# A change to a kernel

A Trainium2 kernel in Tile for eight cores. Each change is traced through the code before it is run; then its result is given, and at the end why.

## The inputs

From the reference program:

~~~python
D_MODEL = 1024
BATCH = 1
SEQ = 2048
DEPTH = 1
D_RNN = D_MODEL
RNN_BLOCKS = 16
RNN_BLOCK = D_RNN // RNN_BLOCKS
CONV_WIDTH = 4
LRU_C = 8.0
N_HEADS = 8
HEAD_DIM = D_MODEL // (2 * N_HEADS)
V_DIM = 2 * HEAD_DIM
D_QK = N_HEADS * 2 * HEAD_DIM
D_ATTN = N_HEADS * V_DIM
Q_BLOCK = 128
SPLIT_SIZES = (D_RNN, D_RNN, D_QK, D_QK, D_ATTN, D_ATTN, 2 * D_MODEL)
D_IN_TOTAL = sum(SPLIT_SIZES)
NORM_EPS = 1e-6
kernel_name = "hawk_diffattn_gated_parallel_block"
_first_inputs = setup_float32
_narrow_inputs = setup_float32
~~~

The reference program's inputs, by name, type and shape, before any split over the cores:

~~~text
x: bfloat16 [1, 2048, 1024]
pre_g: bfloat16 [1, 1024]
post_g: bfloat16 [1, 1024]
w_in: bfloat16 [1, 1024, 8192]
conv_w: bfloat16 [1, 4, 1024]
conv_b: bfloat16 [1, 1024]
lru_wa: bfloat16 [1, 16, 64, 64]
lru_ba: bfloat16 [1, 16, 64]
lru_wx: bfloat16 [1, 16, 64, 64]
lru_bx: bfloat16 [1, 16, 64]
lru_a: bfloat16 [1, 1024]
attn_lq1: bfloat16 [1, 64]
attn_lk1: bfloat16 [1, 64]
attn_lq2: bfloat16 [1, 64]
attn_lk2: bfloat16 [1, 64]
subln_g: bfloat16 [1, 128]
w_br_rnn: bfloat16 [1, 1024, 1024]
w_br_attn: bfloat16 [1, 1024, 1024]
w_out: bfloat16 [1, 1024, 1024]
~~~

## The kernel

This version passes the check below.

~~~python
import concourse.bass as bass
import concourse.tile as tile
from concourse import mybir
from concourse.kernels.custom_comms.mesh import tile_mesh_alltoall_device
from concourse.replica_groups import get_cc_xor_peer_info
ALL = ("core_a", "core_b", "hbm")
F32 = mybir.dt.float32
BF = mybir.dt.bfloat16
ACT = mybir.ActivationFunctionType
ALU = mybir.AluOpType
AX = mybir.AxisListType
GROUPS = [list(range(8))]
EPS = 1e-6
LAM_INIT = 0.2
BOUND = 64.0
THR = (BOUND * 8.0) ** 2
def input_shard_spec():
    return {
        "conv_w": (None, None, ALL),
        "conv_b": (None, ALL),
        "lru_wa": (None, ALL, None, None),
        "lru_wx": (None, ALL, None, None),
        "lru_ba": (None, ALL, None),
        "lru_bx": (None, ALL, None),
        "lru_a": (None, ALL),
    }
def kernel(tc, ins, outs):
    nc = tc.nc
    out = outs[0]
    pid = nc.sync.partition_id()
    V, S, G, T = nc.vector, nc.scalar, nc.gpsimd, nc.tensor
    from contextlib import ExitStack
    with ExitStack() as st:
        cst = st.enter_context(tc.tile_pool(name="cst", bufs=1))
        big = st.enter_context(tc.tile_pool(name="big", bufs=1))
        ov = st.enter_context(tc.tile_pool(name="ov", bufs=1))
        wk = st.enter_context(tc.tile_pool(name="wk", bufs=2))
        sm = st.enter_context(tc.tile_pool(name="sm", bufs=4))
        pp = st.enter_context(tc.tile_pool(name="pp", bufs=2, space=bass.MemoryType.PSUM))
        ps_s = st.enter_context(tc.tile_pool(name="pss", bufs=4, space=bass.MemoryType.PSUM))
        ps_o = st.enter_context(tc.tile_pool(name="pso", bufs=2, space=bass.MemoryType.PSUM))
        ET = mybir.EngineType
        man = ExitStack()
        man.enter_context(tc.manual_schedule(engines={ET.PE, ET.SP, ET.Pool}))
        PIECES = ((0, 0, 2), (0, 2, 4), (0, 4, 8), (1, 0, 4), (1, 4, 8))
        ugs = [ov.tile([128, 8, t1 - t0, 128], BF, name=f"ug{p}{t0}", offset=p * 16384 + t0 * 2048) for p, t0, t1 in PIECES]
        def ug(p, t):
            for (pp_, t0, t1), tile_ in zip(PIECES, ugs):
                if pp_ == p and t0 <= t < t1:
                    return tile_[:, :, t - t0, :]
        wgm = ov.tile([128, 8, 2048], BF, name="wgm", offset=32768)
        wA = ov.tile([128, 8, 6, 128], BF, name="wA", offset=81920)
        xo = big.tile([128, 2, 1024], BF, name="xo")
        for p in range(2):
            nc.sync.dma_start(out=xo[:, p, :], in_=ins["x"][0, bass.ds(pid * 128 + p * 1024, 128), :])
        wv = ins["w_in"].rearrange("o (t p) f -> p (o t) f", p=128)
        def load_wA(part):
            return nc.sync.dma_start(out=wA[:, :, part, :], in_=wv[:, :, bass.ds(pid * 128 + part * 1024, 128)])
        def load_wgm(c):
            c0, c1 = c
            return nc.sync.dma_start(out=wgm[:, :, c0:c1], in_=wv[:, :, 6144 + c0:6144 + c1])
        load_wgm((0, 256))
        load_wA(2)
        load_wA(3)
        wg = cst.tile([128, 2, 128], BF, name="wg")
        V.memset(wg[0:64, :, 64:128], 0.0)
        V.memset(wg[64:128, :, 0:64], 0.0)
        for i, n in enumerate(("lru_wa", "lru_wx")):
            for g in range(2):
                nc.sync.dma_start(out=wg[g * 64:(g + 1) * 64, i, g * 64:(g + 1) * 64], in_=ins[n][0, g])
        lam_in = cst.tile([128, 4, 64], BF, name="lam_in")
        for i, n in enumerate(("attn_lq1", "attn_lk1", "attn_lq2", "attn_lk2")):
            nc.sync.dma_start(out=lam_in[:, i, :], in_=ins[n][0, :].partition_broadcast(128))
        prg = cst.tile([8, 128], BF, name="prg")
        S.dma_start(out=prg[:], in_=ins["pre_g"][0].rearrange("(t p) -> t p", p=128))
        prm = cst.tile([17, 128], BF, name="prm")
        S.dma_start(out=prm[0:4, :], in_=ins["conv_w"][0])
        S.dma_start(out=prm[4:5, :], in_=ins["conv_b"][:, :])
        S.dma_start(out=prm[5:6, :], in_=ins["lru_ba"][0].rearrange("g j -> (g j)").unsqueeze(0))
        ident = cst.tile([128, 128], BF, name="ident")
        G.memset(ident[:], 1.0)
        G.affine_select(out=ident[:], in_=ident[:], pattern=[[-1, 128]], compare_op=ALU.is_equal, fill=0.0, base=0, channel_multiplier=1)
        mhalf = cst.tile([128, 8], F32, name="mhalf")
        G.memset(mhalf[:], -0.5)
        for r0, src in ((6, ins["lru_bx"][0].rearrange("g j -> (g j)").unsqueeze(0)), (7, ins["lru_a"][:, :]),
                        (8, ins["subln_g"][:, :]), (9, ins["post_g"][0].rearrange("(t p) -> t p", p=128))):
            G.dma_start(out=prm[r0:r0 + src.shape[0], :], in_=src)
        def rsqrt(dst, src, n):
            G.tensor_tensor(dst, src, mhalf[:, 0:n], ALU.pow)
        qz = big.tile([128, 2048], BF, name="qz")
        kz = big.tile([128, 2048], BF, name="kz")
        lo, hi = slice(0, 64), slice(64, 128)
        uo = big.tile([128, 2, 8, 128], BF, name="uo")
        gcol = cst.tile([128, 8], F32, name="gcol")
        ppr = pp.tile([128, 8], BF, tag="p", name="ppr")
        T.transpose(ppr[:], prg[:], ident[0:8, 0:8])
        V.tensor_copy(gcol[:], ppr[:])
        uns = []
        for p in range(2):
            ss = sm.tile([128, 2], F32, tag="ss", name="ss")
            sq = wk.tile([128, 512], BF, tag="xc", name="sq", bufs=1)
            S.activation(sq[:], xo[:, p, 0:512], ACT.Square, accum_out=ss[:, 0:1])
            sq2 = wk.tile([128, 512], BF, tag="th", name="sq2", bufs=1)
            V.scalar_tensor_tensor(sq2[:], xo[:, p, 512:1024], 1.0, xo[:, p, 512:1024], ALU.mult, ALU.mult, accum_out=ss[:, 1:2])
            ms = sm.tile([128, 1], F32, tag="ms", name="ms")
            V.tensor_scalar(ms[:], ss[:, 0:1], ss[:, 1:2], 1024.0 * EPS, ALU.add, ALU.add)
            rs = sm.tile([128, 1], F32, tag="rs", name="rs")
            rsqrt(rs[:], ms[:], 1)
            un = wk.tile([128, 1024], BF, tag="un", name="un")
            for h in range(2):
                V.tensor_scalar(un[:, h * 512:(h + 1) * 512], xo[:, p, h * 512:(h + 1) * 512], rs[:], 32.0, ALU.mult, ALU.mult)
            uns.append(un)
        with tc.collective(replica_groups=GROUPS, shared_outs=[t_[:] for t_ in ugs], sems=len(PIECES), stream="u") as cc:
            incs = []
            for k, (p, t0, t1) in enumerate(PIECES):
                pt = ps_s.tile([128, t1 - t0, 128], BF, tag="s", name="pt")
                for t in range(t0, t1):
                    T.transpose(pt[:, t - t0, :], uns[p][:, t * 128:(t + 1) * 128], ident[:])
                V.tensor_tensor(uo[:, p, t0:t1, :], pt[:], gcol[:, t0:t1].unsqueeze(2).to_broadcast([128, t1 - t0, 128]), ALU.mult)
                incs.append(cc.remote_dma_broadcast_einops(
                    ugs[k][:].rearrange("p r t k -> p r (t k)"), uo[:, p, t0:t1, :].rearrange("p t k -> p (t k)"),
                    remote_sem=cc.sems[k], repeat="R p f -> S p R f"))
            trig = cc.last_trigger.ins.name
            for k in range(len(PIECES)):
                cc.wait_inc(cc.sems[k], incs[k], acquire=[ugs[k][:]])
        late = []
        for f, arg in ((load_wA, 4), (load_wA, 5), (load_wA, 0), (load_wA, 1), (load_wgm, (256, 1024)), (load_wgm, (1024, 2048))):
            ld = f(arg)
            if not late:
                tc.add_manual_dep(ld.ins, trig, mybir.DependencyInfo(mybir.DependencyClass.Sync, mybir.DependencyReason.DATA), reason="loads after the sends")
            late.append(ld)
        xq = cst.tile([64, 2, 1024], BF, name="xq")
        uq = big.tile([128, 8, 2, 64], BF, name="uq")
        for q in range(2):
            nc.sync.dma_start(out=xq[:, q, :], in_=ins["x"][0, bass.ds(pid * 64 + 1024 + q * 512, 64), :])
            for h in range(2):
                nc.sync.dma_start(out=uq[:, h * 4:h * 4 + 4, q, :], in_=ugs[3 + h][:, bass.ds(pid // 2 + q * 4, 1), :, bass.ds(pid % 2 * 64, 64)].squeeze(1))
        post_b = cst.tile([128, 1024], BF, name="post_b")
        nc.sync.dma_start(out=post_b[:], in_=ins["post_g"][0, :].partition_broadcast(128))
        zb = cst.tile([128, 1], F32, name="zb")
        G.memset(zb[:], 0.0)
        osl = big.tile([128, 16, 128], BF, name="osl")
        G.memset(osl[:], 0.0)
        bones = cst.tile([128, 2], BF, name="bones")
        G.memset(bones[:], 0.0)
        G.memset(bones[0:64, 0:1], 1.0)
        G.memset(bones[64:128, 1:2], 1.0)
        onec = cst.tile([128, 1], BF, name="onec")
        G.memset(onec[:], 1.0)
        xr = big.tile([128, 3 + 2048], BF, name="xr")
        G.memset(xr[:, 0:3], 0.0)
        va = big.tile([128, 16, 129], BF, name="va")
        G.memset(va[:, :, 128:129], 1.0)
        prmf = cst.tile([128, 17], F32, name="prmf")
        ppr = pp.tile([128, 17], BF, tag="p", name="ppr")
        T.transpose(ppr[:], prm[:], ident[0:17, 0:17])
        V.tensor_copy(prmf[:], ppr[:])
        hb = cst.tile([128, 2], F32, name="hb")
        V.tensor_scalar(hb[:], prmf[:, 5:7], 0.5, None, ALU.mult)
        cwf = prmf[:, 0:4]
        ab = cst.tile([128, 4], F32, name="ab")
        S.activation(ab[:, 0:1], prmf[:, 7:8], ACT.Abs)
        S.activation(ab[:, 0:1], ab[:, 0:1], ACT.Exp, scale=-1.0)
        S.activation(ab[:, 0:1], ab[:, 0:1], ACT.Ln, bias=1.0)
        V.tensor_scalar(ab[:, 1:2], prmf[:, 7:8], -1.0, 0.0, ALU.mult, ALU.max)
        V.tensor_tensor(ab[:, 2:3], ab[:, 0:1], ab[:, 1:2], ALU.add)
        sp4 = cst.tile([128, 2], F32, name="sp4")
        V.tensor_scalar(sp4[:, 0:1], ab[:, 2:3], 4.0, None, ALU.mult)
        V.tensor_scalar(sp4[:, 1:2], ab[:, 2:3], -4.0, None, ALU.mult)
        subf = cst.tile([128, 1], F32, name="subf")
        V.tensor_scalar(subf[:], prmf[:, 8:9], (1.0 - LAM_INIT) * 0.5, None, ALU.mult)
        pg32 = cst.tile([128, 8], F32, name="pg32")
        V.tensor_scalar(pg32[:], prmf[:, 9:17], 32.0, None, ALU.mult)
        gt = big.tile([128, 2, 8, 256], BF, name="gt")
        W = {"later": lambda k, fn: fn()}
        def gm_unit(u):
            ps = pp.tile([128, 2, 256], F32, tag="p", name="ps")
            for j in range(2):
                col = (u * 2 + j) * 128
                for t in range(8):
                    T.matmul(ps[:, j, 0:128], wgm[:, t, col:col + 128], uo[:, 0, t, :], start=t == 0, stop=t == 7)
                for t in range(8):
                    T.matmul(ps[:, j, 128:256], wgm[:, t, col:col + 128], uq[:, t, :, :], start=t == 0, stop=t == 7)
                if j == 0:
                    yield
            tg = wk.tile([128, 2, 256], BF, tag="tg", name="tg", bufs=1)
            S.activation(tg[:], ps[:], ACT.Tanh, scale=0.5)
            d = (u % 4) * 2
            def evac():
                V.tensor_scalar(gt[:, u // 4, d:d + 2, :], tg[:], 0.5, 0.5, ALU.mult, ALU.add)
            W["later"](1, evac)
            yield
        def gm_half(u, p):
            ps = pp.tile([128, 2, 128], F32, tag="p", name="ps")
            for j in range(2):
                col = (u * 2 + j) * 128
                for t in range(8):
                    rhs = uo[:, 0, t, :] if p == 0 else uq[:, t, :, :]
                    T.matmul(ps[:, j, :], wgm[:, t, col:col + 128], rhs, start=t == 0, stop=t == 7)
            tg = wk.tile([128, 2, 128], BF, tag="tg", name="tg", bufs=1)
            S.activation(tg[:], ps[:], ACT.Tanh, scale=0.5)
            d = (u % 4) * 2
            def evac():
                V.tensor_scalar(gt[:, u // 4, d:d + 2, p * 128:p * 128 + 128], tg[:], 0.5, 0.5, ALU.mult, ALU.add)
            W["later"](1, evac)
        gm_half(0, 0)
        def mm(ps, part, c, ts):
            for t in ts:
                T.matmul(ps, wA[:, t, part, :], ug(c // 2, t)[:, (c % 2) * 4:(c % 2) * 4 + 4, :], start=t == 0, stop=t == 7)
        def qk_mm(tiles, p, t0, t1):
            for g in range(4):
                mm(tiles[g][:], 2 + g % 2, p * 2 + g // 2, range(t0, t1))
        def qk_evac(tiles, p):
            res = []
            for g in range(4):
                c, n = p * 2 + g // 2, g % 2
                tk = slice(c * 512, (c + 1) * 512)
                ps = tiles[g]
                sqn = wk.tile([128, 512], BF, tag="sqn", name="sqn", bufs=4)
                if n == 0:
                    V.tensor_copy(qz[:, tk], ps[:])
                    V.tensor_tensor(sqn[:], qz[:, tk], qz[:, tk], ALU.mult)
                else:
                    S.copy(kz[:, tk], ps[:])
                    S.activation(sqn[:], ps[:], ACT.Square)
                res.append((n, c, sqn))
            return res
        pnq = ps_o.tile([128, 16, 2, 2], F32, tag="o", name="pnq")
        def qk_norm(res):
            for n, c, sqn in res:
                for k in range(4):
                    T.matmul(pnq[:, c * 4 + k, n, :], sqn[:, k * 128:(k + 1) * 128], bones[:], start=True, stop=True)
        t0 = [ps_s.tile([128, 512], F32, tag="s", name="pqk") for _ in range(4)]
        qk_mm(t0, 0, 0, 2)
        qk_mm(t0, 0, 2, 4)
        qk_mm(t0, 0, 4, 8)
        r0 = qk_evac(t0, 0)
        t1 = [ps_s.tile([128, 512], F32, tag="s", name="pqk") for _ in range(4)]
        qk_mm(t1, 1, 0, 4)
        qk_norm(r0)
        qk_mm(t1, 1, 4, 8)
        r1 = qk_evac(t1, 1)
        sza = big.tile([128, 16, 128], BF, name="sza")
        def vza(u):
            pl, tg_ = (pp, "p") if u < 5 else (ps_s, "s")
            ps = pl.tile([128, 2, 256], F32, tag=tg_, name="ps")
            for j in range(2):
                ti = u * 2 + j
                for t in range(8):
                    T.matmul(ps[:, j, :], ug(ti // 8, t)[:, ti % 8, :], wA[:, t, 4:6, :], start=t == 0, stop=t == 7)
            ti = u * 2
            tz = wk.tile([128, 2, 128], F32, tag="tz", name="tz")
            S.activation(tz[:], ps[:, :, 128:256], ACT.Tanh, scale=0.5)
            if u == 7:
                S.copy(va[:, ti:ti + 2, 0:128], ps[:, :, 0:128])
            else:
                V.tensor_copy(va[:, ti:ti + 2, 0:128], ps[:, :, 0:128])
            W["later"](1, lambda: V.scalar_tensor_tensor(sza[:, ti:ti + 2, :], tz[:], 1.0, ps[:, :, 128:256], ALU.add, ALU.mult))
        yrs = big.tile([128, 8, 2, 128], BF, name="yrs")
        a = ov.tile([128, 2048], F32, name="a", offset=65536)
        m2 = ov.tile([128, 2048], F32, name="m2", offset=73728)
        bb = ov.tile([128, 2048], F32, name="bb", offset=94208)
        lam_t = cst.tile([128, 64], F32, name="lam_t")
        lam_s = cst.tile([128, 4], F32, name="lam_s")
        for i in range(2):
            V.scalar_tensor_tensor(lam_t[:], lam_in[:, 2 * i, :], 1.0, lam_in[:, 2 * i + 1, :], ALU.mult, ALU.mult, accum_out=lam_s[:, i:i + 1])
        S.activation(lam_s[:, 0:2], lam_s[:, 0:2], ACT.Exp)
        V.tensor_tensor(lam_s[:, 2:3], lam_s[:, 0:1], lam_s[:, 1:2], ALU.subtract)
        lam = cst.tile([128, 1], F32, name="lam")
        V.tensor_scalar(lam[:], lam_s[:, 2:3], LAM_INIT, None, ALU.add)
        def xr_proj(c):
            ps = ps_s.tile([128, 512], F32, tag="s", name="ps")
            mm(ps[:], 0, c, range(8))
            S.copy(xr[:, 3 + c * 512:3 + (c + 1) * 512], ps[:])
            xc = wk.tile([128, 512], F32, tag="xc", name="xc", bufs=1)
            S.activation(xc[:], xr[:, c * 512:c * 512 + 512], ACT.Identity, bias=prmf[:, 4:5], scale=cwf[:, 0:1])
            for k in range(1, 3):
                V.scalar_tensor_tensor(xc[:], xr[:, c * 512 + k:c * 512 + k + 512], cwf[:, k:k + 1], xc[:], ALU.mult, ALU.add)
            xb = W[f"xb{c}"] = wk.tile([128, 512], BF, tag="xb", name="xb", bufs=3)
            V.scalar_tensor_tensor(xb[:], xr[:, c * 512 + 3:c * 512 + 515], cwf[:, 3:4], xc[:], ALU.mult, ALU.add)
        def lru(c):
            xb = W[f"xb{c}"]
            tk = slice(c * 512, (c + 1) * 512)
            pr = ps_s.tile([128, 512], F32, tag="s", name="pr")
            T.matmul(pr[:], wg[:, 0, :], xb[:], start=True, stop=True)
            tr = wk.tile([128, 512], F32, tag="tr", name="tr")
            S.activation(tr[:], pr[:], ACT.Tanh, bias=hb[:, 0:1], scale=0.5)
            pi = ps_s.tile([128, 512], F32, tag="s", name="pi")
            T.matmul(pi[:], wg[:, 1, :], xb[:], start=True, stop=True)
            ti_ = wk.tile([128, 512], BF, tag="ti", name="ti_")
            S.activation(ti_[:], pi[:], ACT.Tanh, bias=hb[:, 1:2], scale=0.5)
            S.activation(a[:, tk], tr[:], ACT.Exp, bias=sp4[:, 1:2], scale=sp4[:, 1:2])
            th = wk.tile([128, 512], F32, tag="th", name="th", bufs=1)
            S.activation(th[:], tr[:], ACT.Tanh, bias=sp4[:, 0:1], scale=sp4[:, 0:1])
            (V if c == 3 else G).tensor_tensor(tr[:], a[:, tk], a[:, tk], ALU.mult)
            V.scalar_tensor_tensor(m2[:, tk], tr[:], 1.0, th[:], ALU.add, ALU.mult)
            V.scalar_tensor_tensor(bb[:, tk], ti_[:], 1.0, xb[:], ALU.add, ALU.mult)
        zss = {}
        def silu(c, ps, zero):
            tz2 = wk.tile([128, 512], F32, tag="tz2", name="tz2", bufs=1)
            S.activation(tz2[:], ps[:], ACT.Tanh, scale=0.5, bias=zero)
            def evac():
                zss[c] = wk.tile([128, 512], BF, tag="sqn", name="zs", bufs=4)
                V.scalar_tensor_tensor(zss[c][:], tz2[:], 1.0, ps[:], ALU.add, ALU.mult)
            return evac
        held = []
        for step in ("x0", "v0", "x1", "v1", "x2", "n", "l0", "v2", "x3", "v3", "l1", "o", "z2", "l2", "v4", "w", "l3", "z3", "v5", "v6", "L", "d", "v7"):
            if step[0] == "v":
                vza(int(step[1]))
            elif step[0] == "x":
                xr_proj(int(step[1]))
            elif step[0] == "l":
                lru(int(step[1]))
            elif step[0] == "z":
                c = int(step[1])
                ps = pp.tile([128, 512], F32, tag="p", name="ps")
                mm(ps[:], 1, c, range(8))
                silu(c, ps, 0.0)()
            elif step == "d":
                W["later"] = lambda k, fn: held.append(fn)
            elif step == "L":
                nok = nc.values_load(oki[0:1, 0:1], min_val=0, max_val=2)
            elif step == "n":
                qk_norm(r1)
                nm1 = cst.tile([128, 4], BF, name="nm1")
                V.tensor_reduce(nm1[:].rearrange("p (n c) -> p n c", n=2), pnq[:].rearrange("p t n c -> p n c t"), AX.X, ALU.max)
            elif step == "o":
                pk = ps_o.tile([2, 2, 128], BF, tag="o", name="pk")
                for n in range(2):
                    T.transpose(pk[:, n, :], nm1[:, n * 2:n * 2 + 2], ident[:])
                nm2 = cst.tile([2, 4], F32, name="nm2")
                V.tensor_reduce(nm2[:, 0:2], pk[:], AX.X, ALU.max)
                V.tensor_tensor(nm2[:, 2:3], nm2[:, 0:1], nm2[:, 1:2], ALU.mult)
                okb = cst.tile([2, 1], BF, name="okb")
                V.tensor_scalar(okb[:], nm2[:, 2:3], THR, None, ALU.is_le)
            else:
                pk2 = ps_o.tile([1, 1], F32, tag="o", name="pk2")
                T.matmul(pk2[:], okb[:], bones[0:2, 0:1], start=True, stop=True)
                oki = cst.tile([1, 1], mybir.dt.int32, name="oki")
                V.tensor_copy(oki[:], pk2[:])
        S.activation(m2[:], m2[:], ACT.Sqrt)
        man.close()
        man = ExitStack()
        man.enter_context(tc.manual_schedule(engines={ET.PE, ET.SP, ET.Pool, ET.DVE}))
        pz = [pp.tile([128, 512], F32, tag="p", name="pz") for _ in range(2)]
        for c in range(2):
            mm(pz[c][:], 1, c, range(8))
        with tc.If(nok < 2, preferred_fallthrough_block=True):
            for i in range(16):
                qs = slice(i * 128, (i + 1) * 128)
                nk = (i + 1) * 128
                nch = (nk + 511) // 512
                po = ps_o.tile([128, 2, 256], F32, tag="o", name="po")
                for c, rows in enumerate((lo, hi)):
                    mx = sm.tile([128, 4], F32, tag="mx", name="mx")
                    for ch in range(nch):
                        w = min(512, nk - ch * 512)
                        ps = ps_s.tile([128, 512], F32, tag="s", name="ps")
                        T.matmul(ps[:, 0:w], qz[rows, qs], kz[rows, ch * 512:ch * 512 + w], start=True, stop=True)
                        if ch == nch - 1:
                            dm = wk.tile([128, 128], F32, tag="dm", name="dm", bufs=1)
                            V.tensor_copy(dm[:], ps[:, w - 128:w])
                            G.affine_select(out=dm[:], in_=dm[:], pattern=[[-1, 128]], compare_op=ALU.is_ge, fill=-3e38, base=0, channel_multiplier=1)
                            V.reduce_max(mx[:, ch:ch + 1], dm[:], axis=AX.X)
                            if w > 128:
                                m1 = sm.tile([128, 1], F32, tag="m1", name="m1")
                                V.reduce_max(m1[:], ps[:, 0:w - 128], axis=AX.X)
                                V.tensor_tensor(mx[:, ch:ch + 1], mx[:, ch:ch + 1], m1[:], ALU.max)
                        else:
                            V.reduce_max(mx[:, ch:ch + 1], ps[:], axis=AX.X)
                    nf = sm.tile([128, 1], F32, tag="nf", name="nf")
                    V.tensor_reduce(nf[:], mx[:, 0:nch], AX.X, ALU.max, negate=True)
                    V.tensor_scalar(nf[:], nf[:], 0.125, None, ALU.mult)
                    for ch in range(nch):
                        w = min(512, nk - ch * 512)
                        ps = ps_s.tile([128, 512], F32, tag="s", name="ps")
                        T.matmul(ps[:, 0:w], qz[rows, qs], kz[rows, ch * 512:ch * 512 + w], start=True, stop=True)
                        ex = wk.tile([128, 512], BF, tag="un", name="ex")
                        S.activation(ex[:, 0:w], ps[:, 0:w], ACT.Exp, bias=nf[:], scale=0.125)
                        if ch == nch - 1:
                            G.affine_select(out=ex[:, w - 128:w], in_=ex[:, w - 128:w], pattern=[[-1, 128]], compare_op=ALU.is_ge, fill=0.0, base=0, channel_multiplier=1)
                        for k in range(w // 128):
                            j = ch * 4 + k
                            pm = ps_s.tile([128, 128], BF, tag="s", name="pm")
                            T.transpose(pm[:], ex[:, k * 128:(k + 1) * 128], ident[:])
                            pj = wk.tile([128, 128], BF, tag="ya", name="pj", bufs=7)
                            V.tensor_copy(pj[:], pm[:])
                            T.matmul(po[:, c, 0:129], pj[:], va[:, j, :], start=j == 0 and c == 0, stop=j == i, skip_group_check=True)
                ri = sm.tile([128, 2], F32, tag="ri", name="ri")
                V.reciprocal(ri[:], po[:, :, 128])
                l2 = sm.tile([128, 1], F32, tag="l2", name="l2")
                V.tensor_tensor(l2[:], ri[:, 1:2], lam[:], ALU.mult)
                t2 = wk.tile([128, 128], F32, tag="t2", name="t2")
                V.tensor_scalar(t2[:], po[:, 1, 0:128], l2[:], None, ALU.mult)
                V.scalar_tensor_tensor(osl[:, i, :], po[:, 0, 0:128], ri[:, 0:1], t2[:], ALU.mult, ALU.subtract)
            V.memset(qz[:], 0.0)
            V.memset(zb[:], 0.0)
            V.memset(va[:, :, 0:128], 0.0)
        man.close()
        man2 = ExitStack()
        man2.enter_context(tc.manual_schedule(engines={ET.PE, ET.SP, ET.DVE}))
        pending = []
        def later(k, fn):
            if W.get("now"):
                fn()
            else:
                pending.append([k, fn])
        def tick():
            due = [p for p in pending if p[0] <= 1]
            pending[:] = [[k - 1, fn] for k, fn in pending if k > 1]
            for _, fn in due:
                fn()
        W["later"] = later
        for fn in held:
            fn()
        for c in range(2):
            silu(c, pz[c], zb[:])()
        def prod(c):
            tk = slice(c * 512, (c + 1) * 512)
            V.tensor_tensor(bb[:, tk], bb[:, tk], m2[:, tk], ALU.mult)
        def scan(c):
            tk = slice(c * 512, (c + 1) * 512)
            h = m2
            V.tensor_tensor_scan(h[:, tk], a[:, tk], bb[:, tk], 0.0 if c == 0 else h[:, c * 512 - 1:c * 512], ALU.mult, ALU.add)
        def exchange():
            W["yrv"] = ov.tile([128, 8, 2, 128], BF, name="yrv", offset=90112)
            tile_mesh_alltoall_device(
                tc, W["yrv"][:].rearrange("p r a k -> p r (a k)"), yrs[:].rearrange("p r a k -> p r (a k)"), replica_groups=GROUPS, stream="r")
            for n, o, src in (("wbr", 0, "w_br_rnn"), ("wba", 16384, "w_br_attn"), ("wo", 65536, "w_out")):
                W[n] = ov.tile([128, 8, 1024], BF, name=n, offset=o)
                nc.sync.dma_start(out=W[n][:], in_=ins[src].rearrange("o (t p) f -> p (o t) f", p=128))
        def yr(c):
            tk = slice(c * 512, (c + 1) * 512)
            ydst = yrs[:, c * 4:c * 4 + 4, 0, :] if c < 2 else yrs[:, :, 1, (c - 2) * 64:(c - 2) * 64 + 64]
            ns = 4 if c < 2 else 8
            V.scalar_tensor_tensor(
                ydst, m2[:, tk].rearrange("p (s k) -> p s k", s=ns), 0.25,
                zss[c][:].rearrange("p (s k) -> p s k", s=ns), ALU.mult, ALU.mult)
            if c == 3:
                exchange()
        gmi = [None]
        def gms():
            for u in range(1, 8):
                yield from gm_unit(u)
        def rnn():
            g = gmi[0] = gms()
            gm_half(0, 1)
            yield
            for k in range(10):
                next(g)
                if k % 2:
                    prod(k // 2) if k < 8 else None
                    yr(k // 2 - 1) if k > 2 else None
                elif k > 1:
                    scan(k // 2 - 1)
                yield
        def br_r(p, pls=((pp, "p"), (pp, "p"))):
            if p == 0:
                W["trg"] = ov.tile([128, 8, 256], BF, name="trg", offset=81920)
            pk_ = slice(p * 128, (p + 1) * 128)
            for d4 in range(2):
                pl, tg_ = pls[d4]
                ps = pl.tile([128, 4, 128], F32, tag=tg_, name="ps")
                for j in range(4):
                    dt = d4 * 4 + j
                    for e in range(8):
                        T.matmul(ps[:, j, :], W["wbr"][:, e, dt * 128:(dt + 1) * 128], W["yrv"][:, e, p, :], start=e == 0, stop=e == 7)
                    if j == 1:
                        yield
                V.tensor_tensor(W["trg"][:, d4 * 4:d4 * 4 + 4, pk_], ps[:], gt[:, 0, d4 * 4:d4 * 4 + 4, pk_], ALU.mult)
                yield
        yas = [big.tile([128, 8, w], BF, name=f"yas{p}") for p, w in enumerate((128, 64, 64))]
        yav = [big.tile([128, 8, w], BF, name=f"yav{p}") for p, w in enumerate((128, 64, 64))]
        def send(p, ot, og, r0, nr):
            with tc.collective(replica_groups=GROUPS, shared_outs=[og[:]], sems=2, stream=f"o{p}") as cc:
                for arm in tc.SwitchCoreId([ET.Pool], n=256):
                    me = arm.logical % 8
                    to = get_cc_xor_peer_info(arm.logical, me, node_id_4=arm.node_id_4)
                    for n in range(2):
                        cs = slice(n * 512, (n + 1) * 512)
                        cc.remote_dma(og[:, me, cs], ot[:, cs], remote_sem=cc.sems[n], pid=to.peer_pid,
                                      routing_id=to.peer_routing_id, dma_engine_mask=to.peer_dma_mask)
                    if me == 0:
                        inc = sum(
                            bin(get_cc_xor_peer_info(arm.logical ^ r, r, node_id_4=arm.node_id_4).peer_dma_mask).count("1")
                            for r in range(8))
                        for n in range(2):
                            cc.wait_inc(cc.sems[n], inc, acquire=[og[:, :, n * 512:(n + 1) * 512]])
            with tc.If(pid == 0, preferred_fallthrough_block=True):
                for n in range(2):
                    cs = slice(n * 512, (n + 1) * 512)
                    nc.sync.dma_start(
                        out=out[0, r0:r0 + nr, cs].rearrange("(r k) f -> k r f", r=8), in_=og[:, :, cs]
                    )
        def tail0(p=0):
            pk_ = slice(p * 128, (p + 1) * 128)
            mT = ov.tile([128, 8, 128], BF, name=f"mT{p}", offset=86016 + p * 2048)
            for d4 in range(2):
                ps = pp.tile([128, 4, 128], F32, tag="p", name="ps")
                for j in range(4):
                    dt = d4 * 4 + j
                    for e in range(8):
                        T.matmul(ps[:, j, :], W["wba"][:, e, dt * 128:(dt + 1) * 128], yav[p][:, e, :], start=e == 0, stop=e == 7)
                    if j == 1:
                        yield
                tm = wk.tile([128, 4, 128], F32, tag="tz2", name="tm", bufs=1)
                V.tensor_tensor(tm[:], ps[:], gt[:, 1, d4 * 4:d4 * 4 + 4, pk_], ALU.mult)
                V.tensor_tensor(mT[:, d4 * 4:d4 * 4 + 4, :], tm[:], W["trg"][:, d4 * 4:d4 * 4 + 4, pk_], ALU.add)
                yield
            yy = ov.tile([128, 2, 512], F32, name="yy", offset=94208)
            s2 = sm.tile([128, 4], F32, tag="s2", name="s2")
            ysq = wk.tile([128, 512], BF, tag="xc", name="ysq", bufs=1)
            yf = yy[:].rearrange("p n f -> p (n f)")
            for n, (c0, w) in enumerate(((0, 512), (512, 512))):
                cs = slice(c0, c0 + w)
                ps = pp.tile([128, 512], F32, tag="p", name="ps")
                for dt in range(8):
                    T.matmul(ps[:, 0:w], mT[:, dt, :], W["wo"][:, dt, cs], start=dt == 0, stop=dt == 7)
                    if dt == 3:
                        yield
                S.activation(ysq[:, 0:w], ps[:, 0:w], ACT.Square, accum_out=s2[:, n:n + 1])
                def evac(cs=cs, ps=ps, w=w):
                    V.scalar_tensor_tensor(yf[:, cs], ps[:, 0:w], 32.0, post_b[:, cs], ALU.mult, ALU.mult)
                later(1, evac)
                yield
            ms = sm.tile([128, 1], F32, tag="ms", name="ms")
            V.tensor_scalar(ms[:], s2[:, 1:2], s2[:, 0:1], 1024.0 * EPS, ALU.add, ALU.add)
            rs = sm.tile([128, 1], F32, tag="rs", name="rs")
            rsqrt(rs[:], ms[:], 1)
            ot = wk.tile([128, 1024], BF, tag="un", name="ot")
            def fin():
                for n in range(2):
                    cs = slice(n * 512, (n + 1) * 512)
                    V.scalar_tensor_tensor(ot[:, cs], yy[:, n, :], rs[:], xo[:, p, cs], ALU.mult, ALU.add)
            later(2, fin)
            def out_():
                og = ov.tile([128, 8, 1024], BF, name="og0", offset=32768)
                send(0, ot, og, 0, 1024)
            later(4, out_)
            yield
        def tailT(p):
            k0 = 64 + p * 64
            pk_ = slice(k0, k0 + 64)
            mT = ov.tile([128, 8, 64], BF, name=f"mT{p}", offset=87040 + p * 1024)
            for d4 in range(2):
                ps = ps_s.tile([128, 4, 64], F32, tag="s", name="ps")
                for j in range(4):
                    dt = d4 * 4 + j
                    for e in range(8):
                        T.matmul(ps[:, j, :], W["wba"][:, e, dt * 128:(dt + 1) * 128], yav[p][:, e, :], start=e == 0, stop=e == 7)
                tm = wk.tile([128, 4, 64], F32, tag="tz2", name="tm", bufs=1)
                V.tensor_tensor(tm[:], ps[:], gt[:, 1, d4 * 4:d4 * 4 + 4, pk_], ALU.mult)
                V.tensor_tensor(mT[:, d4 * 4:d4 * 4 + 4, :], tm[:], W["trg"][:, d4 * 4:d4 * 4 + 4, pk_], ALU.add)
                yield
            banks = [ps_s.tile([128, 4, 64], F32, tag="s", name="ps") for _ in range(2)]
            for dh in range(2):
                for eh in range(2):
                    for j in range(4):
                        e0 = (eh * 4 + j) * 128
                        for dt in range(dh * 4, dh * 4 + 4):
                            T.matmul(banks[eh][:, j, :], W["wo"][:, dt, e0:e0 + 128], mT[:, dt, :],
                                     start=dt == 0 and j == 0, stop=dt == 7, skip_group_check=True)
                if dh == 0:
                    yield
            yts, sqs = [], []
            for eh in range(2):
                ps = banks[eh]
                sqT = wk.tile([128, 4, 64], BF, tag="sqT", name="sqT")
                S.activation(sqT[:], ps[:], ACT.Square)
                yT = wk.tile([128, 4, 64], BF, tag="yT", name="yT")
                V.tensor_tensor(yT[:], ps[:], pg32[:, eh * 4:eh * 4 + 4].unsqueeze(2).to_broadcast([128, 4, 64]), ALU.mult)
                yts.append(yT)
                sqs.append(sqT)
            yield
            py = pp.tile([64, 1024], BF, tag="p", name="py")
            pq = pp.tile([64, 1], F32, tag="p", name="pq")
            for eh in range(2):
                for j in range(4):
                    T.matmul(pq[:], sqs[eh][:, j, :], onec[:], start=eh == 0 and j == 0, stop=eh == 1 and j == 3)
                for j in range(4):
                    e0 = (eh * 4 + j) * 128
                    T.transpose(py[:, e0:e0 + 128], yts[eh][:, j, :], ident[:])
            ms = sm.tile([64, 1], F32, tag="ms", name="ms")
            V.tensor_scalar(ms[:], pq[:], 1.0, 1024.0 * EPS, ALU.mult, ALU.add)
            rs = sm.tile([64, 1], F32, tag="rs", name="rs")
            G.tensor_tensor(rs[:], ms[:], mhalf[0:64, 0:1], ALU.pow)
            yield
            ot = wk.tile([64, 1024], BF, tag="un", name="ot")
            xres = xq[:, p - 1, :]
            for n in range(2):
                cs = slice(n * 512, (n + 1) * 512)
                V.scalar_tensor_tensor(ot[:, cs], py[:, cs], rs[:], xres[:, cs], ALU.mult, ALU.add)
            og = ov.tile([64, 8, 1024], BF, name=f"og{p}", offset=49152 if p == 1 else 0)
            send(p, ot, og, 512 + p * 512, 512)
            yield
        batches = [(i, j0, min(4, i + 1 - j0)) for i in range(16) for j0 in range(0, i + 1, 4)]
        pts, pos = {}, {}
        def emit_S(b):
            i, j0, n = batches[b]
            qs = slice(i * 128, (i + 1) * 128)
            ps = [ps_s.tile([128, 4, 128], F32, tag="s", name="ps") for _ in range(2)]
            for jj in range(n):
                j = j0 + jj
                for c, rows in enumerate((lo, hi)):
                    T.matmul(ps[c][:, jj, :], kz[rows, j * 128:(j + 1) * 128], qz[rows, qs], start=True, stop=True)
            pt = wk.tile([128, 2, 4, 128], BF, tag="pt", name="pt", bufs=4)
            for c in range(2):
                S.activation(pt[:, c, 0:n], ps[c][:, 0:n], ACT.Exp, scale=0.125)
            if j0 + n == i + 1:
                af = G.affine_select(out=pt[:, :, n - 1], in_=pt[:, :, n - 1], pattern=[[0, 2], [1, 128]], compare_op=ALU.is_ge, fill=0.0, base=0, channel_multiplier=-1)
                W["mask"] = af.ins.name
            pts[b] = pt
        def emit_AV(b):
            i, j0, n = batches[b]
            if j0 == 0:
                pos[i] = ps_o.tile([128, 2, 256], F32, tag="o", name="po")
            po, pt = pos[i], pts.pop(b)
            for jj in range(n):
                j = j0 + jj
                for c in range(2):
                    T.matmul(po[:, c, 0:129], pt[:, c, jj, :], va[:, j, :], start=j == 0 and c == 0, stop=j == i, skip_group_check=True)
            if j0 + n < i + 1:
                return None, []
            ri = sm.tile([128, 2], F32, tag="ri", name="ri")
            l2 = sm.tile([128, 1], F32, tag="l2", name="l2")
            t2 = wk.tile([128, 128], F32, tag="t2", name="t2")
            o = wk.tile([128, 128], F32, tag="o", name="o", bufs=4)
            ss = sm.tile([128, 1], F32, tag="ss", name="ss")
            ya = wk.tile([128, 128], BF, tag="ya", name="ya", bufs=7)
            def norm():
                ms = sm.tile([128, 1], F32, tag="ms", name="ms")
                G.tensor_scalar(ms[:], ss[:], 1.0 / 128, EPS, ALU.mult, ALU.add)
                rs = sm.tile([128, 1], F32, tag="rs", name="rs")
                rsqrt(rs[:], ms[:], 1)
                later(2, lambda: V.scalar_tensor_tensor(ya[:], o[:], rs[:], sza[:, i, :], ALU.mult, ALU.mult))
            return ya, [
                lambda: V.reciprocal(ri[:], po[:, :, 128]),
                lambda: V.tensor_tensor(l2[:], ri[:, 1:2], lam[:], ALU.mult),
                lambda: V.scalar_tensor_tensor(t2[:], po[:, 1, 0:128], l2[:], osl[:, i, :], ALU.mult, ALU.subtract),
                lambda: V.scalar_tensor_tensor(o[:], po[:, 0, 0:128], ri[:, 0:1], t2[:], ALU.mult, ALU.subtract),
                lambda: V.scalar_tensor_tensor(t2[:], o[:], 1.0, o[:], ALU.mult, ALU.mult, accum_out=ss[:]),
                norm,
            ]
        def emit_T(i, ya):
            pm = pp.tile([128, 128], BF, tag="p", name="pm")
            T.transpose(pm[:], ya[:], ident[:])
            if i < 8:
                S.activation(yas[0][:, i, :], pm[:], ACT.Copy, scale=subf[:])
            else:
                r2 = (i % 4) * 2
                S.activation(yas[i // 4 - 1][:, r2:r2 + 2, :], pm[:].rearrange("p (s k) -> p s k", s=2), ACT.Copy, scale=subf[:])
            if i in (7, 11, 15):
                q = {7: 0, 11: 1, 15: 2}[i]
                tile_mesh_alltoall_device(tc, yav[q][:], yas[q][:], replica_groups=GROUPS, stream=f"a{q}")
        def chain():
            yield from rnn()
            yield from gmi[0]
            yield from br_r(0)
            yield from tail0()
            yield from r1_
        r1_ = br_r(1, ((pp, "p"), (ps_s, "s")))
        fill = chain()
        pend = []
        AHEAD = 2
        nb = len(batches)
        cost = [n + 2 + (8 if i < 4 else 0) for i, _, n in batches]
        used, done, total = 0, 0, 30
        span = sum(cost[:-2])
        for b in range(AHEAD):
            emit_S(b)
        for b in range(nb):
            if b % 2 == 0:
                for b2 in (b + 2, b + 3):
                    if b2 < nb:
                        emit_S(b2)
            used += cost[b]
            while done < min(total, total * used // span):
                next(fill, None)
                done += 1
            ya, steps = emit_AV(b)
            due = [p for p in pending if p[0] <= 1]
            pending[:] = [[k - 1, fn] for k, fn in pending if k > 1]
            due = [fn for _, fn in due]
            pend = [(d - 1, i, y) for d, i, y in pend]
            while pend and pend[0][0] <= 0:
                _, i, y = pend.pop(0)
                due.append(lambda i=i, y=y: emit_T(i, y))
            for k in range(max(len(steps), len(due))):
                for l in (steps, due):
                    if k < len(l):
                        l[k]()
            if ya is not None:
                pend.append((6 if batches[b][0] < 6 else 3, batches[b][0], ya))
        t1_, t2_ = tailT(1), tailT(2)
        for g in (r1_, r1_, t1_):
            next(g)
            tick()
        for _, i, y in pend:
            emit_T(i, y)
        for g in (t1_, t1_, t1_, t1_, t1_, t2_, t2_, t2_, t2_, t2_, t2_):
            next(g)
            tick()
        man2.close()
~~~

## The check

Each version is built for the chip and then run in the instruction-level simulator with its race detector on. The run must end, and the outputs must be finite and agree with the reference within bounds. A version can fail by a data race, a semaphore race, a deadlock, NaN or inf, wrong values, a read of memory that it has not written, or a refusal by the build. The simulator fills memory that was never written with NaN and refuses most reads of bytes that still belong to an earlier tile. Tile gives a tile its slot at its first write; tiles of one tag take their slots in the order in which the code first writes them, while other ready work may be reordered; a deadlock over slots is found when the kernel is built.

## Change 1, to the kernel above

~~~diff
--- before.py
+++ after.py
@@ -139,6 +139,8 @@
         nc.sync.dma_start(out=post_b[:], in_=ins["post_g"][0, :].partition_broadcast(128))
         zb = cst.tile([128, 1], F32, name="zb")
         G.memset(zb[:], 0.0)
+        ob = cst.tile([128, 1], F32, name="ob")
+        G.memset(ob[:], 1.0)
         osl = big.tile([128, 16, 128], BF, name="osl")
         G.memset(osl[:], 0.0)
         bones = cst.tile([128, 2], BF, name="bones")
@@ -249,13 +251,13 @@
                 for t in range(8):
                     T.matmul(ps[:, j, :], ug(ti // 8, t)[:, ti % 8, :], wA[:, t, 4:6, :], start=t == 0, stop=t == 7)
             ti = u * 2
-            tz = wk.tile([128, 2, 128], F32, tag="tz", name="tz")
-            S.activation(tz[:], ps[:, :, 128:256], ACT.Tanh, scale=0.5)
+            tz = wk.tile([128, 2, 128], F32, tag="tz", name="tz", bufs=3)
             if u == 7:
                 S.copy(va[:, ti:ti + 2, 0:128], ps[:, :, 0:128])
             else:
                 V.tensor_copy(va[:, ti:ti + 2, 0:128], ps[:, :, 0:128])
-            W["later"](1, lambda: V.scalar_tensor_tensor(sza[:, ti:ti + 2, :], tz[:], 1.0, ps[:, :, 128:256], ALU.add, ALU.mult))
+            S.activation(tz[:], ps[:, :, 128:256], ACT.Tanh, scale=0.5)
+            W["later"](1, lambda: V.scalar_tensor_tensor(sza[:, ti:ti + 2, :], tz[:], 1.0 if u < 5 else ob[:], ps[:, :, 128:256], ALU.add, ALU.mult))
         yrs = big.tile([128, 8, 2, 128], BF, name="yrs")
         a = ov.tile([128, 2048], F32, name="a", offset=65536)
         m2 = ov.tile([128, 2048], F32, name="m2", offset=73728)
@@ -304,7 +306,7 @@
                 V.scalar_tensor_tensor(zss[c][:], tz2[:], 1.0, ps[:], ALU.add, ALU.mult)
             return evac
         held = []
-        for step in ("x0", "v0", "x1", "v1", "x2", "n", "l0", "v2", "x3", "v3", "l1", "o", "z2", "l2", "v4", "w", "l3", "z3", "v5", "v6", "L", "d", "v7"):
+        for step in ("x0", "v0", "x1", "v1", "x2", "n", "l0", "v2", "x3", "v3", "l1", "o", "z2", "l2", "v4", "w", "l3", "z3", "d", "v5", "v6", "L", "v7"):
             if step[0] == "v":
                 vza(int(step[1]))
             elif step[0] == "x":
@@ -395,6 +397,7 @@
                 V.scalar_tensor_tensor(osl[:, i, :], po[:, 0, 0:128], ri[:, 0:1], t2[:], ALU.mult, ALU.subtract)
             V.memset(qz[:], 0.0)
             V.memset(zb[:], 0.0)
+            V.memset(ob[:], 1.0)
             V.memset(va[:, :, 0:128], 0.0)
         man.close()
         man2 = ExitStack()
~~~

### Trace

1. The diff, hunk by hunk.
 - Hunk 1 adds `ob`, [128,1] F32 in `cst`, set to 1.0 by a Pool memset.
 - Hunk 2 gives tag `tz` three slots, moves the Tanh after the `va` copy, and uses `ob[:]` as the scalar of the `sza` product for u ≥ 5.
 - Hunk 3 moves step "d" before "v5" and "L" after "v6".
 - Hunk 4 adds a DVE memset of `ob` to 1.0 inside the If.

2. `ob` has one writer before the If, `G.memset(ob[:], 1.0)`, covering all 128 partitions. The If body rewrites the same value, so either branch leaves 1.0. The readers are closures run after the If, and both writes are earlier accesses of the same tile. In `scalar_tensor_tensor(sza, tz, ob[:], ps, add, mult)` the tensor inputs are one SBUF tile (`tz`) and one PSUM tile (`ps`). The Trainium skill's VectorE page allows a [P,1] operand as a scalar, and its PSUM page limits only tensor inputs from PSUM, to one. Every operand starts at partition 0. The operand is legal and its value unchanged.

3. Does the reordered Tanh break anything? `tz` is first written by the Tanh and read only by the closure, still later. For u = 5 DVE copies `ps[:, :, 0:128]` and then ACT reads columns 128:256 of the same bank; Tile orders two engines on one bank. For u = 7 both reads are on ACT. `va` receives the same values.

4. Which closures are held? Before, "d" stood ahead of v7 only. Now v5, v6 and v7 append to `held`. `u`, `ti`, `tz` and `ps` are locals of each `vza` call, so each closure keeps its own values: ti = 10, 12, 14.
 Live `tz` tiles: v4's closure runs at once, then three tiles remain live against `bufs=3`. Exactly enough.

5. PSUM tag "s" has four slots. v5, v6 and v7 occupy three until their closures, which come after the If. l3's `pr` and `pi` are released after their Tanhs, before any wait on a held closure. No other "s" tile is needed between v5 and v7, as z3 and the two `pz` tiles use "p". So one "s" slot enters the If.

6. Can the If body run with one slot? Suspected: two tiles of "s" alive together.
 - i = 0, nch = 1: the first `ps` is read by `tensor_copy(dm)` and is then finished. The second `ps` is last read by the Exp into `ex`. Only then comes `pm`, finished by its copy to `pj`.
 - i = 7, nch = 2: ch = 0 gives `reduce_max` on `ps`, then ch = 1 takes the next tile. The exp pass does `ps`, then four `pm` tiles in series.
 - i = 15, nch = 4: the same chain, the last chunk having two reads of `ps` before `nf`.
 No tile needs a later "s" tile before its own last reader. Slots come from a free pool, so a held neighbour need not be freed first. `po` uses the separate tag "o". One slot suffices.

7. After the If the held products run first on DVE, then both `silu` calls. Their inputs (Tanh results, `ps`, `ob`, `pz`) do not depend on later PE work. `emit_S(0)` and `emit_S(1)` want four "s" slots; PE waits for the held products, which wait for nothing in `emit_S`. No cycle. `sza` is first read by the `ya` product, which is issued later on DVE.

8. "L" after "v6": `oki` is written in step "w", well before. `nok` is loaded before the If.

9. Space per partition, in bytes, tiles padded to 32.
 - `ov` ends at 94208 + 8192 = 102400.
 - `big`: 55360.
 - `cst`, with `ob`: 8832.
 - `sm`: nine tags × 4 × 32 = 1152.
 - `wk`: xc 2048, th 2048, un 4096, tg 1024, sqn 4096, tz 3072, xb 3072, tr 4096, ti 2048, tz2 2048, dm 512, ya 1792, t2 1024, sqT 1024, yT 1024, pt 8192, o 2048, together 43264.
 Total 211008. The Trainium skill's SBUF page gives about 208 KiB usable, which leaves about 1,800. It fits on the printed tiles; any reserve inside the helper calls is not visible.

10. Weighing: the riskiest change is three "s" slots held across the If. It is closed by `S.activation(ex[:, 0:w], ps[:, 0:w], ...)` standing before `pm`, so the body needs one slot at a time. The narrow SBUF margin is the remaining doubt. The forecast is a pass.

Verdict before the run: it passes the check (chance of passing: 85 in 100).

### Result

The version deadlocked.

~~~text
concourse.bass_interp.DeadlockException: Deadlock detected!
Tile og0_4842 (needed by I-4844, InstRemoteDMABroadcastHostgenTriggerAnt from kernel.py::478) is waiting for a slot of tag 'offset=32768 bytes=16384 bufs=1 align_bytes=32' of pool 'ov' (bufs=1); live tiles on the bytes of that tag's free slots: wgm_127.
Tile og1_5669 (needed by I-5671, InstRemoteDMABroadcastHostgenTriggerAnt from kernel.py::478) is waiting for a slot of tag 'offset=49152 bytes=16384 bufs=1 align_bytes=32' of pool 'ov' (bufs=1); live tiles on the bytes of that tag's free slots: wgm_127.
Tile ps_810 (needed by I-807, BassTileConditionalBlock from kernel.py::350) is waiting for a slot of tag 's' of pool 'pss' (bufs=4); only 3 of that tag's slots are held (by ps_711, ps_731, ps_765), but this control-flow block can't start until as many are free as its body uses.
Tile wo_3856 (needed by I-3857, InstDMACopy from kernel.py::434) is waiting for a slot of tag 'offset=65536 bytes=16384 bufs=1 align_bytes=32' of pool 'ov' (bufs=1); live tiles on the bytes of that tag's free slots: a_419, m2_420.
If the tiles on a line above must be live at the same time, raise bufs= for their tag or give some of them another tag.
If tiles on the same bytes must be live at the same time, give one of them other bytes, for example with offset= or a larger ring window.
Core 0, ins I-3255, InstTensorScalarPtr from kernel.py::260 deadlocked waiting for instruction I-3250, InstMemset from kernel.py::400 to complete in instruction I-3255
Core 0, ins I-3256, InstTensorScalarPtr from kernel.py::260 deadlocked waiting for instruction I-3250, InstMemset from kernel.py::400 to complete in instruction I-3256
Core 0, ins I-3256, InstTensorScalarPtr from kernel.py::260 deadlocked waiting for instruction I-3255, InstTensorScalarPtr from kernel.py::260 to start in instruction I-3256
[cut]
~~~

## Trying a fix

The line that names `ps_810` says that the If block waits for slots of tag "s": `bufs=4`, three are held by `ps_711`, `ps_731` and `ps_765`, and the block starts only when as many are free as its body uses. One is free, so the body counts for more than one. Those three are likely the `ps` tiles of v5, v6 and v7, kept by their closures. I-3255 in turn waits for I-3250, the memset of `ob` inside the block. This is a cycle. Moving "d" before "v5" with `ob[:]` as scalar set it off; step 6 counted live tiles, not the block's demand. The message is cut. The repair must empty all held "s" slots before the If and keep the products deferred. `sza` can hold the gate meanwhile without new space.

~~~diff
--- before.py
+++ after.py
@@ -258,5 +258,9 @@
                 V.tensor_copy(va[:, ti:ti + 2, 0:128], ps[:, :, 0:128])
             S.activation(tz[:], ps[:, :, 128:256], ACT.Tanh, scale=0.5)
-            W["later"](1, lambda: V.scalar_tensor_tensor(sza[:, ti:ti + 2, :], tz[:], 1.0 if u < 5 else ob[:], ps[:, :, 128:256], ALU.add, ALU.mult))
+            zin = ps[:, :, 128:256]
+            if u >= 5:
+                zin = sza[:, ti:ti + 2, :]
+                S.copy(zin, ps[:, :, 128:256])
+            W["later"](1, lambda: V.scalar_tensor_tensor(sza[:, ti:ti + 2, :], tz[:], 1.0 if u < 5 else ob[:], zin, ALU.add, ALU.mult))
         yrs = big.tile([128, 8, 2, 128], BF, name="yrs")
         a = ov.tile([128, 2048], F32, name="a", offset=65536)
~~~

The `ps` tiles of v5, v6 and v7 end at an ACT copy before the If, so all four "s" slots can be free for the block. The closures need only `tz`, three tiles in three slots, `ob` and `sza`, none of which the body allocates. The in-place product reads and writes the same elements, with SBUF inputs all starting at partition 0. No space is added. The new risk is one more bf16 rounding of the gate on six tiles, which is small. Chance of passing: 88 in 100.

The patched version passed the check.

The run confirms that the stall is gone with every product still deferred; it was not run on a chip. The patch takes only the `ps` tiles of v5, v6 and v7 out of the closures, which bears out that these were the three held. The products still wait for the memset of `ob` in the block, but they no longer hold a slot that the block needs. It does not by itself show that the repair "must empty all held "s" slots": freeing fewer was not tried. The patch cures the fault for the check. It gives up the unrounded gate input for u ≥ 5, now bf16 in `sza`, and adds three ACT copies.

## Why change 1 failed

The message gives the deciding rule: a control-flow block cannot start until as many slots are free as its body uses. The kernel before the change deferred only v7's product, which read nothing that the If writes, so no write in the block held that product back. Whether its slot was still held when the If started is not printed.

On a chip. The build stops while the instructions are being ordered, so no program exists and nothing reaches a chip.

The trace in hindsight. Step 6 went wrong: "One slot suffices." It followed the If body tile by tile, as if the body could start and take slots while its own tiles finished. Step 5 had already counted the one free slot correctly. Step 10 repeats step 6's error when it says that the body needs one slot at a time.

Step 7 then found "No cycle" by looking only at `emit_S`. It lists `ob` among the products' inputs but skips `V.memset(ob[:], 1.0)` inside the If, which their read of `ob` has to wait for. Step 2 saw that write and asked only about its value. Step 1 has a slip without effect here: hunk 3 moves only "d", since "L" already stood after "v6".

Step 9's total of 211008 recounts correctly, and the patched version adds nothing to it, since the copy goes into `sza`.

To carry over. When a change keeps more tiles of a tag live across an If whose body uses that tag, count the free slots against everything the block must have before it starts, not against one tile at a time, and check whether the held tiles' last readers wait on a write inside the block.
